# Two-layer encoder trunk with windowed attention, gated recurrence and squared-ReLU feed-forward

A Trainium2 kernel in Tile, and a series of changes to it. Each change is traced through the code, then its result is given.

The kernel runs two sequences of 512 rows through two layers; each layer runs a bidirectional gated recurrence (`hgrn`), windowed attention with a sink, gated output projections, layer norm, a squared-ReLU feed-forward block and a second layer norm. Activations are stored transposed in `Fm` objects of eight `X` tiles, as hi and lo float32r parts, and `mm3` forms an fp32-like product from three TensorE matmuls into one `mm` PSUM bank. ScalarE does activations and many copies, VectorE and GpSimd do elementwise work, and DMAs stream weights through the three-buffer `raw` tag to `w` or `X` tiles and spill head outputs and gates to DRAM. `weave` interleaves the recurrence of one pair of heads with the projections of the next, and the feed-forward loop adds two hidden blocks per trip into the eight `acc` tiles. Semaphores and slot releases come from tracked tile dependences; tiles of one tag take their slots in the code order of their first writes.

## The inputs

The reference program's inputs, by name, type and shape:

~~~text
x_prompt: float32 [1, 512, 1024]
x_sample: float32 [1, 512, 1024]
w_in: float32 [2, 1024, 5376]
att_sink: float32 [2, 8]
hgrn_lb: float32 [2, 2, 512]
hgrn_norm_g: float32 [2, 64]
w_proj_att: float32 [2, 512, 1024]
w_proj_hgrn: float32 [2, 512, 1024]
w_out: float32 [2, 1024, 1024]
ln1_g: float32 [2, 1024]
ln1_b: float32 [2, 1024]
w_ff1: float32 [2, 1024, 4096]
w_ff2: float32 [2, 4096, 1024]
ln2_g: float32 [2, 1024]
ln2_b: float32 [2, 1024]
~~~

## The kernel

This version passes the check below.

~~~python
from contextlib import ExitStack
import numpy as np
import concourse.bass as bass
import concourse.tile as tile
from concourse import mybir
from concourse._compat import with_exitstack
F32 = mybir.dt.float32
F32R = mybir.dt.float32r
U8 = mybir.dt.uint8
AF = mybir.ActivationFunctionType
ALU = mybir.AluOpType
AX = mybir.AxisListType
PSUM = bass.MemoryType.PSUM
DEPTH = 2
D = 1024
SEQ = 512
NG = 2
P = 128
KT = D // P
DFF = 4 * D
ALPHA = (2 * DEPTH) ** 0.25
LN_EPS = 1e-5
RMS_EPS = 1e-6
NEG = -1.0e30
ROPE_THETA = 500000.0
ROPE_DIM = 16
C_AQ, C_AK, C_AV = 0, 512, 640
C_HQ, C_FF, C_FB, C_HI, C_HG = 768, 1280, 1792, 2304, 2816
C_GA, C_GB = 3328, 4352
K_COS, K_SIN, K_MASK, K_ID, K_ONE, K_END = 0, 512, 1024, 1408, 1536, 1664
LEVELS = (1, 2, 4, 8, 16, 32, 64)
SHORT = LEVELS[:5]
CHUNKS = ((0, 1, 2), (3, 2, 1))
M_END = (1 + len(SHORT)) * 32
def shape_constants():
    half = ROPE_DIM // 2
    inv = np.power(
        np.float32(ROPE_THETA),
        -np.arange(0, ROPE_DIM, 2, dtype=np.float32) / np.float32(ROPE_DIM),
    ).astype(np.float32)
    ang = np.arange(SEQ, dtype=np.float32)[None, :] * inv[:, None]
    c = np.zeros((P, K_END), np.float32)
    m = np.zeros((P, M_END), np.float32)
    c[:, K_COS:K_COS + SEQ] = 1.0
    for r in range(P):
        d = r % 64
        if d < ROPE_DIM:
            c[r, K_COS:K_COS + SEQ] = np.cos(ang[d % half])
            c[r, K_SIN:K_SIN + SEQ] = np.sin(ang[d % half]) * (-1.0 if d < half else 1.0)
    q = np.arange(P)[:, None]
    j = np.arange(P)[None, :]
    c[:, K_MASK:K_MASK + P] = np.where(j >= q, 0.0, NEG)
    c[:, K_MASK + 2 * P:K_MASK + 3 * P] = np.where(j <= q, 0.0, NEG)
    c[:, K_ID:K_ID + P] = np.eye(P, dtype=np.float32)
    c[:, K_ONE:K_ONE + P] = np.where(q // 64 == j // 64, 1.0 / 64.0, 0.0)
    s = np.arange(P)[:, None]
    r = s % 32
    i = np.arange(32)[None, :]
    m[:, :32] = r == i
    for n, h in enumerate(SHORT):
        m[:, (n + 1) * 32:(n + 2) * 32] = (r // (2 * h) == i // (2 * h)) & (r // h != i // h)
    return c, m
@with_exitstack
def tile_encoder_trunk(
    ctx: ExitStack,
    tc: tile.TileContext,
    x_prompt, x_sample, w_in, att_sink, hgrn_lb, hgrn_norm_g, w_proj_att, w_proj_hgrn,
    w_out, ln1_g, ln1_b, w_ff1, w_ff2, ln2_g, ln2_b, cst, msk,
    y_prompt, y_sample,
):
    nc = tc.nc
    glob = ctx.enter_context(tc.tile_pool(name="glob", bufs=1))
    psum = ctx.enter_context(tc.tile_pool(name="psum", bufs=4, space=PSUM))
    dram = ctx.enter_context(tc.tile_pool(name="dram", bufs=1, space=bass.MemoryType.DRAM))
    xin = [x_prompt[0], x_sample[0]]
    yout = [y_prompt[0], y_sample[0]]
    x_res = dram.tile([NG * SEQ, D], F32, name="x_res")
    o_sp = [dram.tile([8, P, NG * SEQ], F32, name=f"o_sp{l}") for l in range(DEPTH)]
    gates = [dram.tile([2, KT, P, NG * SEQ], F32, name=f"gates{l}") for l in range(DEPTH)]
    def mm_ps():
        return psum.tile([P, 512], F32, tag="mm", name="mm")
    def sm_ps():
        return psum.tile([P, 512], F32, tag="sm", name="sm")
    def raw_tile():
        return glob.tile([P, 1024], F32, tag="raw", name="raw", bufs=3)
    def w_tile():
        return glob.tile([P, 2, 1024], F32R, tag="w", name="w", bufs=3)
    def slots(pool):
        return lambda: pool.tile([P, 2048], F32R, tag="X", name="X", bufs=8)
    ident = glob.tile([P, P], F32, name="ident")
    nc.scalar.dma_start(ident, cst[:, K_ID:K_ID + P])
    def split(hi, lo, src, eng=None, first=None):
        (first or nc.scalar.copy)(hi, src)
        (eng or nc.gpsimd).tensor_tensor(lo, src, hi.bitcast(F32), op=ALU.subtract)
    def pool_copy(dst, src):
        nc.gpsimd.tensor_scalar(dst, src, 1.0, None, op0=ALU.mult)
    def load_w(srcs, first=None, second=None):
        raw = raw_tile()
        rv = raw.rearrange("p (k n) -> p k n", n=P)
        k = 0
        for s in srcs:
            n = s.shape[0] // P
            nc.sync.dma_start(rv[:, k:k + n, :], s.rearrange("(k p) n -> p k n", p=P))
            k += n
        w = w_tile()
        split(w[:, 0, :k * P], w[:, 1, :k * P], raw[:, :k * P], second, first)
        return w.rearrange("p a (k n) -> p a k n", n=P)
    def mm3(ps, steps):
        n = len(steps)
        for i, (ah, al, bh, bl) in enumerate(steps):
            nc.tensor.matmul(ps, ah, bh, start=(i == 0), stop=False)
            nc.tensor.matmul(ps, ah, bl, start=False, stop=False)
            nc.tensor.matmul(ps, al, bh, start=False, stop=(i == n - 1))
    class Fm:
        def __init__(self, alloc):
            self.t = {
                (g, q, a): alloc().rearrange("p (k t) -> p k t", t=SEQ)
                for g in range(NG) for q in range(2) for a in range(2)
            }
        def at(self, g, k, a):
            return self.t[g, k // 4, a][:, k % 4, :]
        def put(self, j, nat):
            g, t0 = divmod(j * P, SEQ)
            for q in range(2):
                ps = sm_ps()
                for k in range(4):
                    nc.tensor.transpose(
                        ps[:, k * P:(k + 1) * P], nat[:, (4 * q + k) * P:(4 * q + k + 1) * P], ident
                    )
                pv = ps.rearrange("p (k t) -> p k t", t=P)
                hi = self.t[g, q, 0][:, :, t0:t0 + P]
                nc.scalar.copy(hi, pv)
                nc.vector.tensor_tensor(
                    self.t[g, q, 1][:, :, t0:t0 + P], pv, hi.bitcast(F32), op=ALU.subtract
                )
    def project(w, x, g, ks=range(KT)):
        ps = mm_ps()
        mm3(ps, [(w[:, 0, i], w[:, 1, i], x.at(g, k, 0), x.at(g, k, 1)) for i, k in enumerate(ks)])
        return ps
    def layer_norm(y, gb, st):
        s6 = st.tile([P, 2, nc.vector.BN_STATS_DIM], F32, tag="s6", name="s6", bufs=2)
        for n in range(2):
            nc.vector.bn_stats(s6[:, n], y[:, n * 512:(n + 1) * 512])
        mv = st.tile([P, nc.vector.BN_AGGR_DIM], F32, tag="mv", name="mv", bufs=2)
        nc.vector.bn_aggr(mv, s6)
        rs = st.tile([P, 1], F32, tag="rs", name="rs", bufs=2)
        nc.scalar.activation(out=rs, in_=mv[:, 1:2], func=AF.Sqrt, bias=LN_EPS)
        nc.vector.reciprocal(rs, rs)
        nb = st.tile([P, 1], F32, tag="nb", name="nb", bufs=2)
        nc.vector.tensor_scalar(nb, mv[:, 0:1], rs, -1.0, op0=ALU.mult, op1=ALU.mult)
        a, b = y[:, :512], y[:, 512:]
        nc.scalar.activation(out=b, in_=b, func=AF.Identity, bias=nb, scale=rs)
        nc.vector.scalar_tensor_tensor(a, a, mv[:, 0:1], gb[0][0], op0=ALU.subtract, op1=ALU.mult)
        nc.vector.tensor_tensor(b, b, gb[0][1], op=ALU.mult)
        nc.vector.scalar_tensor_tensor(a, a, rs, gb[1][0], op0=ALU.mult, op1=ALU.add)
        nc.gpsimd.tensor_tensor(b, b, gb[1][1], op=ALU.add)
    def gate_maker(l, x, pool):
        todo = [(w, m) for w in range(2) for m in range(KT)]
        def gate(n=1):
            for _ in range(n):
                if not todo:
                    return
                which, m = todo.pop(0)
                c0 = (C_GA, C_GB)[which] + m * P
                w = load_w([w_in[l][:, c0:c0 + P]])
                for g in range(NG):
                    gt = pool.tile([P, SEQ], F32, tag="gt", name="gt", bufs=2)
                    nc.scalar.activation(out=gt, in_=project(w, x, g), func=AF.Sigmoid)
                    nc.sync.dma_start(gates[l][which, m][:, g * SEQ:(g + 1) * SEQ], gt)
                    yield
        return gate
    def hgrn(l, x, gate):
        with tc.tile_pool(name=f"hg{l}", bufs=1) as hp:
            mk = hp.tile([P, M_END], U8, name="mk")
            mk_raw = raw_tile()
            nc.sync.dma_start(mk_raw[:, :M_END], msk)
            nc.vector.tensor_copy(mk, mk_raw[:, :M_END])
            ones = hp.tile([P, P], F32R, name="ones")
            nc.sync.dma_start(mk_raw[:, P * 2:P * 3], cst[:, K_ONE:K_ONE + P])
            nc.vector.tensor_copy(ones, mk_raw[:, P * 2:P * 3])
            bd = [hp.tile([P, 2, SEQ], F32, name=f"bd{g}") for g in range(NG)]
            near = [hp.tile([P, 4, 2, 32], F32, name=f"near{g}") for g in range(NG)]
            at = [hp.tile([P, 4, 2, P], F32, name=f"at{g}") for g in range(NG)]
            st = [hp.tile([P, 2, 3, P], F32, name=f"st{g}") for g in range(NG)]
            for t in bd + near + at + st:
                nc.gpsimd.memset(t, 0.0)
            def t2k(dt=F32):
                return hp.tile([P, SEQ], dt, tag="t2k", name="t2k", bufs=5)
            def prep(p, u):
                for col in (C_FF, C_FB, C_HQ, C_HI, C_HG):
                    if l == 0 and p == 0 and col == C_FF:
                        w = w_first
                    else:
                        w = load_w(
                            [w_in[l][:, col + p * P:col + (p + 1) * P]],
                            *((nc.vector.tensor_copy, nc.vector) if l == 0 and p == 0 and col in (C_FB,) else ()),
                        )
                    for g in range(NG):
                        ps = project(w, x, g)
                        r = u[g]
                        if col in (C_FF, C_FB):
                            d = int(col == C_FB)
                            if not d:
                                r["f"] = hp.tile([P, 2, SEQ], F32, tag="F", name="F", bufs=3)
                                r["k"] = hp.tile([P, 2, SEQ], F32, tag="K", name="K", bufs=4)
                            f = r["f"][:, 1 - d]
                            nc.scalar.activation(out=f, in_=ps, func=AF.Sigmoid)
                            if l:
                                nc.gpsimd.tensor_scalar(
                                    f, f, oml[:, d, p:p + 1], lb[:, d, p:p + 1], op0=ALU.mult, op1=ALU.add
                                )
                            nc.gpsimd.tensor_scalar(r["k"][:, d], f, -1.0, 1.0, op0=ALU.mult, op1=ALU.add)
                        elif col == C_HQ:
                            sg = t2k()
                            nc.scalar.activation(out=sg, in_=ps, func=AF.Sigmoid)
                            q = t2k()
                            nc.vector.scalar_tensor_tensor(
                                q, ps, 0.125, sg, op0=ALU.mult, op1=ALU.mult
                            )
                            r["q"] = hp.tile([P, 2, SEQ], F32, tag="Q", name="Q", bufs=4)
                            nc.vector.tensor_tensor(
                                r["q"], q.unsqueeze(1).to_broadcast([P, 2, SEQ]), r["f"], op=ALU.mult
                            )
                            r["q0"] = q
                        elif col == C_HI:
                            vt = t2k()
                            nc.scalar.copy(vt, ps)
                            ps = sm_ps()
                            for c in range(4):
                                s = slice(c * P, (c + 1) * P)
                                nc.tensor.transpose(ps[:, s], vt[:, s], ident)
                            v = hp.tile([P, 4, P], F32, tag="V", name="V", bufs=2)
                            nc.scalar.copy(v, ps)
                            r["v"] = v
                        else:
                            sg = t2k()
                            nc.scalar.activation(out=sg, in_=ps, func=AF.Sigmoid)
                            hg = hp.tile([P, SEQ], F32, tag="hg", name="hg", bufs=2)
                            nc.vector.tensor_tensor(hg, ps, sg, op=ALU.mult)
                            r["hg"] = hg
                        yield
            def keys(r, h):
                return bass.AP(
                    r["k"].tensor, r["k"].offset, [list(r["k"].ap[0]), [2 * h, SEQ // (2 * h)], [SEQ + h, 2], [1, h]]
                )
            def queries(r, h):
                return bass.AP(
                    r["q"].tensor, r["q"].offset, [list(r["q"].ap[0]), [2 * h, SEQ // (2 * h)], [SEQ + h, 2], [1, h]]
                )
            def spread(g, src):
                for e in range(2):
                    hs = slice(64 * e, 64 * e + 64)
                    dst = bd[g][hs, e, :]
                    if len(src.shape) == 4:
                        dst = dst.rearrange("p (n x h) -> p n x h", x=2, h=src.shape[3])
                    if e:
                        nc.vector.tensor_copy(dst, src[hs])
                    else:
                        nc.scalar.copy(dst, src[hs])
            def quads(g, lhs, swap):
                ps = sm_ps()
                for c in range(4):
                    for i in range(4):
                        o = c * P + 32 * (i ^ swap)
                        nc.tensor.matmul(
                            ps[32 * i:32 * i + 32, c * 64:(c + 1) * 64].rearrange("p (e t) -> p e t", e=2),
                            lhs(c, i), bd[g][:, :, o:o + 32], start=True, stop=True,
                            tile_position=(0, 32 * i),
                        )
                return ps
            def keep(g, ps, n):
                nc.vector.copy_predicated(
                    near[g].rearrange("p c e t -> p (c e) t"),
                    mk[:, n * 32:(n + 1) * 32].unsqueeze(1).to_broadcast([P, 8, 32]),
                    ps[:, :256].rearrange("p (c t) -> p c t", t=32),
                )
            def opening(g, r):
                kd = r["kd"] = hp.tile([P, SEQ], F32, tag="kx", name="kd", bufs=2)
                nc.vector.tensor_tensor(kd, r["k"][:, 0], r["k"][:, 1], op=ALU.add)
                spread(g, r["q0"])
            def diagonal(g, r):
                kd = r["kd"]
                keep(g, quads(g, lambda c, i: kd[:, c * P + 32 * i:c * P + 32 * i + 32], 0), 0)
            def short(g, r, n, h):
                spread(g, queries(r, h))
                kx = hp.tile([P, SEQ], F32, tag="kx", name="kx", bufs=2)
                nc.scalar.copy(kx.rearrange("p (n x h) -> p n x h", x=2, h=h), keys(r, h))
                ps = quads(g, lambda c, i: kx[:, c * P + 32 * i:c * P + 32 * i + 32], 0)
                keep(g, ps, n + 1)
            def middle(g, r):
                spread(g, queries(r, 32))
                ps = quads(
                    g, lambda c, i: r["k"][:, i % 2, c * P + 32 * i:c * P + 32 * i + 32], 1
                )
                A, N = at[g], near[g]
                for i in range(4):
                    hs = slice(32 * i, 32 * i + 32)
                    o = 32 * (i ^ 1)
                    eng = nc.scalar.copy if i % 2 else nc.vector.tensor_copy
                    eng(
                        A[hs, :, :, o:o + 32].rearrange("p c e t -> p (c e) t"),
                        ps[hs, :256].rearrange("p (c t) -> p c t", t=32),
                    )
                    nc.vector.tensor_copy(A[hs, :, :, hs], N[hs])
            def far(g, r):
                spread(g, queries(r, 64))
                ps = sm_ps()
                for c in range(4):
                    for d in range(2):
                        hs = slice(64 * d, 64 * d + 64)
                        o = c * P + 64 * (1 - d)
                        nc.tensor.matmul(
                            ps[hs, c * P:(c + 1) * P].rearrange("p (e t) -> p e t", e=2),
                            r["k"][:, d, c * P + 64 * d:c * P + 64 * d + 64],
                            bd[g][:, :, o:o + 64], start=True, stop=True,
                        )
                for d in range(2):
                    hs = slice(64 * d, 64 * d + 64)
                    nc.scalar.copy(
                        at[g][hs, :, :, 64 - 64 * d:128 - 64 * d].rearrange("p c e t -> p (c e) t"),
                        ps[hs].rearrange("p (c t) -> p c t", t=64),
                    )
            def grow(r, h):
                nb = SEQ // (2 * h)
                t = r["f"]
                qx = queries(r, h)
                tq = bass.AP(
                    t.tensor, t.offset + 1, [list(t.ap[0]), [2, nb], [2 * nb - 1, 2], [0, h]]
                )
                nc.vector.tensor_tensor(qx, qx, tq, op=ALU.mult)
                tv = t.rearrange("p d (n two) -> p d n two", two=2)
                for d in range(2):
                    kv = r["k"][:, d].rearrange("p (n two h) -> p n two h", two=2, h=h)[:, :, d]
                    nc.vector.tensor_tensor(
                        kv, kv, tv[:, 1 - d, :, 1 - d].unsqueeze(2).to_broadcast([P, nb, h]), op=ALU.mult
                    )
                nt = hp.tile([P, 2, nb], F32, tag=f"tot{h}", name="tot", bufs=2)
                nc.vector.tensor_tensor(nt, tv[:, :, :, 0], tv[:, :, :, 1], op=ALU.mult)
                r["f"] = nt
            def turn(g, d, r):
                ps = sm_ps()
                for i, c in enumerate(CHUNKS[d]):
                    nc.tensor.transpose(
                        ps[:, i * P:(i + 1) * P], r["k"][:, d, c * P:(c + 1) * P], ident
                    )
                kn = hp.tile([P, 3, P], F32, tag="kn", name="kn", bufs=2)
                (nc.vector.tensor_copy if d else nc.scalar.copy)(kn, ps[:, :3 * P])
                return kn
            def states(g, d, r, kn):
                S, v = st[g], r["v"]
                ps = sm_ps()
                for i, c in enumerate(CHUNKS[d]):
                    for e in range(2):
                        hs = slice(64 * e, 64 * e + 64)
                        nc.tensor.matmul(
                            ps[hs, i * 64:(i + 1) * 64], kn[:, i, hs], v[:, c, hs], start=True, stop=True
                        )
                for i, c in enumerate(CHUNKS[d]):
                    for e in range(2):
                        hs = slice(64 * e, 64 * e + 64)
                        dst = S[hs, d, i, hs]
                        src = ps[hs, i * 64:(i + 1) * 64]
                        if i == 0:
                            nc.vector.tensor_copy(dst, src)
                        else:
                            nc.vector.scalar_tensor_tensor(
                                dst, S[hs, d, i - 1, hs], r["f"][hs, 1 - d, c:c + 1], src,
                                op0=ALU.mult, op1=ALU.add,
                            )
            def finish(g, r):
                A, S, v = at[g], st[g], r["v"]
                po = sm_ps()
                for c in range(4):
                    s = slice(c * P, (c + 1) * P)
                    near_mm = [
                        (po[64 * e:64 * e + 64, s], v[:, c, 64 * e:64 * e + 64], A[:, c, e]) for e in range(2)
                    ]
                    state_mm = [
                        (po[:, s], S[:, d, i], r["q"][:, 1 - d, s])
                        for d, i in ((0, c - 1), (1, 2 - c)) if i >= 0
                    ]
                    for first, second in ((near_mm, state_mm),) if c % 2 == 0 else ((state_mm, near_mm),):
                        whole = len(first) if first is near_mm else 1
                        for i, (out, lhs, rhs) in enumerate(first):
                            nc.tensor.matmul(out, lhs, rhs, start=(i < whole), stop=False)
                        whole = len(second) if second is near_mm else 1
                        for i, (out, lhs, rhs) in enumerate(second):
                            nc.tensor.matmul(out, lhs, rhs, start=False, stop=(i >= len(second) - whole))
                sq = t2k()
                nc.scalar.activation(out=sq, in_=po, func=AF.Square)
                parts = [t2k(F32R) for _ in range(2)]
                nc.scalar.copy(parts[0], sq)
                nc.vector.tensor_tensor(parts[1], sq, parts[0].bitcast(F32), op=ALU.subtract)
                o = t2k()
                nc.vector.scalar_tensor_tensor(
                    o, po, normg[:, l:l + 1], r["hg"], op0=ALU.mult, op1=ALU.mult
                )
                r["o"], r["sq"] = o, parts
            def norm(p, u):
                rstd = []
                for r in u:
                    pm = sm_ps()
                    for a in range(2):
                        nc.tensor.matmul(pm, ones, r["sq"][a], start=(a == 0), stop=(a == 1))
                    rstd.append(t2k())
                    nc.scalar.activation(out=rstd[-1], in_=pm, func=AF.Ln, bias=RMS_EPS)
                for g, r in enumerate(u):
                    nc.scalar.activation(out=rstd[g], in_=rstd[g], func=AF.Exp, scale=-0.5)
                    nc.vector.tensor_tensor(r["o"], r["o"], rstd[g], op=ALU.mult)
                    nc.sync.dma_start(o_sp[l][4 + p][:, g * SEQ:(g + 1) * SEQ], r["o"])
            def units(p, u, prev):
                for g in range(NG):
                    opening(g, u[g])
                if prev:
                    norm(p - 1, prev)
                for g in range(NG):
                    diagonal(g, u[g])
                yield
                for n, h in enumerate(LEVELS):
                    for g in range(NG):
                        if h < 32:
                            short(g, u[g], n, h)
                        elif h == 32:
                            middle(g, u[g])
                        else:
                            far(g, u[g])
                        grow(u[g], h)
                    yield
                kn = None
                for g in range(NG):
                    for d in range(2):
                        nxt = turn(g, d, u[g])
                        if kn is not None:
                            states(*kn)
                        kn = (g, d, u[g], nxt)
                states(*kn)
                yield
                for g in range(NG):
                    finish(g, u[g])
                yield
            def blank():
                return [dict() for _ in range(NG)]
            u = blank()
            for _ in prep(0, u):
                pass
            prev = None
            for p in range(4):
                nu = blank()
                weave(units(p, u, prev), prep(p + 1, nu) if p < 3 else gate(5))
                prev, u = u, nu
            norm(3, prev)
    def weave(main, fill):
        for _ in main:
            next(fill, None)
        for _ in fill:
            pass
    def attention(l, x, gate):
        with tc.tile_pool(name=f"at{l}", bufs=1) as ap:
            tab = ap.tile([P, K_ID], F32, name="tab")
            nc.sync.dma_start(tab, cst[:, :K_ID])
            cos, sin = tab[:, K_COS:K_COS + SEQ], tab[:, K_SIN:K_SIN + SEQ]
            mask = tab[:, K_MASK:K_MASK + 3 * P]
            part = [ap.tile([P, SEQ], F32, name=f"part{i}") for i in range(2)]
            for t in part:
                nc.gpsimd.memset(t, 0.0)
            next_part = [0]
            def t2k():
                return ap.tile([P, SEQ], F32, tag="t2k", name="t2k", bufs=4)
            def rope_dup(ps, scale):
                q = t2k()
                nc.scalar.activation(out=q, in_=ps, func=AF.Copy, scale=scale)
                pr = part[next_part[0]]
                next_part[0] ^= 1
                for r in range(0, P, 64):
                    nc.sync.dma_start(pr[r:r + 8], q[r + 8:r + 16])
                    nc.sync.dma_start(pr[r + 8:r + 16], q[r:r + 8])
                t = t2k()
                nc.vector.tensor_tensor(t, pr, sin, op=ALU.mult)
                nc.vector.tensor_tensor(q, q, cos, op=ALU.mult)
                dup = []
                for e in range(2):
                    hs, os = slice(64 * e, 64 * e + 64), slice(64 - 64 * e, 128 - 64 * e)
                    z = ap.tile([P, SEQ], F32, tag="dup", name="dup", bufs=6)
                    nc.vector.tensor_tensor(z[hs], q[hs], t[hs], op=ALU.add)
                    nc.sync.dma_start(z[os], z[hs])
                    dup.append(z)
                return dup
            kst, vn, qst = {}, {}, {}
            def prep_k():
                w = load_w([w_in[l][:, C_AK:C_AK + P]])
                for g in range(NG):
                    for e, z in enumerate(rope_dup(project(w, x, g), 1.0)):
                        for a in range(2):
                            kst[g, e, a] = ap.tile([P, SEQ], F32R, name=f"kst{g}{e}{a}")
                        nc.scalar.copy(kst[g, e, 0], z)
                        nc.vector.tensor_tensor(
                            kst[g, e, 1], z, kst[g, e, 0].bitcast(F32), op=ALU.subtract
                        )
            def prep_v():
                w = load_w([w_in[l][:, C_AV:C_AV + P]])
                for g in range(NG):
                    vt = t2k()
                    nc.scalar.copy(vt, project(w, x, g))
                    ps = sm_ps()
                    for c in range(4):
                        s = slice(c * P, (c + 1) * P)
                        nc.tensor.transpose(ps[:, s], vt[:, s], ident)
                    vn[g] = ap.tile([P, 4, P], F32, name=f"vn{g}")
                    nc.scalar.copy(vn[g], ps)
            def prep_q(p):
                w = load_w([w_in[l][:, C_AQ + p * P:C_AQ + (p + 1) * P]])
                for g in range(NG):
                    qst[p, g] = []
                    for e, z in enumerate(rope_dup(project(w, x, g), 0.125)):
                        t = ap.tile([P, SEQ], F32R, tag="qs", name="qs", bufs=8)
                        nc.scalar.copy(t, z)
                        os = slice(64 - 64 * e, 128 - 64 * e)
                        nc.vector.tensor_tensor(t[os], z[os], t[os].bitcast(F32), op=ALU.subtract)
                        qst[p, g].append(t)
            def span(b):
                k0, k1 = max(b - 1, 0), min(b + 2, 4)
                return k0, k1, (k1 - k0) * P
            def scores(p, g):
                kv, qs = p // 2, qst[p, g]
                m = ap.tile([P, 3, 8], F32, tag="m", name="m", bufs=2)
                den = ap.tile([P, 2, 8], F32, tag="den", name="den", bufs=2)
                sc = {}
                for e in range(2):
                    h = l * 8 + 2 * p + e
                    for b in range(4):
                        k0, k1, n = span(b)
                        i = 4 * e + b
                        ps = sm_ps()
                        for a in range(2):
                            nc.tensor.matmul(
                                ps[:, :n], qs[e][:, b * P:(b + 1) * P],
                                kst[g, kv, a][:, k0 * P:k1 * P], start=(a == 0), stop=(a == 1),
                            )
                        s = ap.tile([P, 3 * P], F32, tag="s", name="s", bufs=16)
                        mo = (k0 - b + 1) * P
                        nc.vector.tensor_tensor_reduce(
                            s[:, :n], ps[:, :n], mask[:, mo:mo + n], 1.0,
                            sink[:, h:h + 1], ALU.add, ALU.max, m[:, 0, i:i + 1],
                        )
                        sc[e, b] = s
                nc.vector.tensor_scalar(m[:, 1], m[:, 0], -1.0, None, op0=ALU.mult)
                for e in range(2):
                    h = l * 8 + 2 * p + e
                    es = slice(4 * e, 4 * e + 4)
                    nc.vector.tensor_scalar(m[:, 2, es], m[:, 1, es], sink[:, h:h + 1], None, op0=ALU.add)
                nc.scalar.activation(out=m[:, 2], in_=m[:, 2], func=AF.Exp)
                for b in range(4):
                    n = span(b)[2]
                    for e in range(2):
                        i = 4 * e + b
                        nc.scalar.activation(
                            out=sc[e, b][:, :n], in_=sc[e, b][:, :n], func=AF.Exp,
                            bias=m[:, 1, i:i + 1], accum_out=den[:, 0, i:i + 1],
                        )
                nc.vector.tensor_tensor(den[:, 0], den[:, 0], m[:, 2], op=ALU.add)
                nc.vector.reciprocal(den[:, 1], den[:, 0])
                return sc, den
            def values(p, g, sc, den):
                kv = p // 2
                po = sm_ps()
                def turn(b):
                    n = span(b)[2]
                    pts = []
                    for e in range(2):
                        i = 4 * e + b
                        s = sc[e, b]
                        nc.vector.tensor_scalar(
                            s[:, :n], s[:, :n], den[:, 1, i:i + 1], None, op0=ALU.mult
                        )
                        ps = sm_ps()
                        for c in range(0, n, P):
                            nc.tensor.transpose(ps[:, c:c + P], s[:, c:c + P], ident)
                        pt = ap.tile([P, 3 * P], F32, tag="pt", name="pt", bufs=4)
                        nc.scalar.copy(pt[:, :n], ps[:, :n])
                        pts.append(pt)
                    return pts
                def weigh(b, pts):
                    k0, k1, n = span(b)
                    for c in range(k1 - k0):
                        for e in range(2):
                            nc.tensor.matmul(
                                po[64 * e:64 * e + 64, b * P:(b + 1) * P],
                                vn[g][:, k0 + c, 64 * kv:64 * kv + 64], pts[e][:, c * P:(c + 1) * P],
                                start=(c == 0), stop=(c == k1 - k0 - 1),
                            )
                pts = turn(0)
                for b in range(4):
                    nxt = turn(b + 1) if b < 3 else None
                    weigh(b, pts)
                    pts = nxt
                o = ap.tile([P, SEQ], F32, tag="o", name="o", bufs=2)
                nc.scalar.copy(o, po)
                nc.sync.dma_start(o_sp[l][p][:, g * SEQ:(g + 1) * SEQ], o)
            fill = gate(16)
            prep_k()
            prep_q(0)
            prep_v()
            next(fill, None)
            todo = [(p, g) for p in range(4) for g in range(NG)]
            live = {}
            for i, (p, g) in enumerate(todo):
                if i == 0:
                    live[0] = scores(p, g)
                if g == 0 and p < 3:
                    prep_q(p + 1)
                if i + 1 < len(todo):
                    live[i + 1] = scores(*todo[i + 1])
                values(p, g, *live.pop(i))
            for _ in fill:
                pass
    xpool = tc.tile_pool(name="X0", bufs=1)
    a_tile = slots(xpool.__enter__())
    xT = Fm(a_tile)
    with tc.tile_pool(name="x0", bufs=1) as x0:
        xs = []
        for j in range(8):
            if j == 4:
                w_first = load_w([w_in[0][:, C_FF:C_FF + P]], pool_copy)
            t = x0.tile([P, D], F32, name=f"x0{j}")
            g, r = divmod(j, 4)
            (nc.scalar if j % 2 else nc.sync).dma_start(t, xin[g][r * P:(r + 1) * P, :])
            xs.append(t)
        for j in range(8):
            xT.put(j, xs[j])
    sink = glob.tile([P, DEPTH * 8], F32, name="sink")
    nc.sync.dma_start(
        sink, att_sink.rearrange("l h -> (l h)").unsqueeze(0).to_broadcast([P, DEPTH * 8])
    )
    normg = glob.tile([P, DEPTH], F32, name="normg")
    for h in range(2):
        nc.sync.dma_start(normg[64 * h:64 * h + 64, :], hgrn_norm_g.rearrange("l e -> e l"))
    lb = glob.tile([P, 2, 4], F32, name="lb")
    oml = glob.tile([P, 2, 4], F32, name="oml")
    def lower_bounds():
        lbraw = raw_tile()[:, :DEPTH * 8].rearrange("p (l d q) -> p l d q", l=DEPTH, d=2)
        for l in range(DEPTH):
            for d in range(2):
                nc.sync.dma_start(lbraw[:, l, d, :], hgrn_lb[l, d].rearrange("(p q) -> q p", q=P))
        lmx = glob.tile([P, 2, 4], F32, name="lmx")
        lex = glob.tile([P, 2, 2, 4], F32, name="lex")
        nc.vector.tensor_tensor(lmx, lbraw[:, 0], lbraw[:, 1], op=ALU.max)
        for l in range(DEPTH):
            nc.vector.tensor_tensor(lex[:, l], lbraw[:, l], lmx, op=ALU.subtract)
        nc.scalar.activation(out=lex, in_=lex, func=AF.Exp)
        nc.vector.tensor_tensor(lmx, lex[:, 0], lex[:, 1], op=ALU.add)
        nc.vector.reciprocal(lmx, lmx)
        nc.vector.tensor_tensor(lb, lex[:, 1], lmx, op=ALU.mult)
        nc.vector.tensor_scalar(oml, lb, -1.0, 1.0, op0=ALU.mult, op1=ALU.add)
    def x_rows(l, j):
        g, r = divmod(j, 4)
        if l == 0:
            return xin[g][r * P:(r + 1) * P, :]
        return x_res[j * P:(j + 1) * P, :]
    for l in range(DEPTH):
        last = l == DEPTH - 1
        with tc.tile_pool(name=f"gt{l}", bufs=1) as gpool:
            gate = gate_maker(l, xT, gpool)
            hgrn(l, xT, gate)
            if not last:
                lower_bounds()
            attention(l, xT, gate)
        w_hg = [load_w([w_proj_hgrn[l][:, m * P:(m + 1) * P]]) for m in range(2)]
        oT = Fm(a_tile)
        for k in (4, 5, 6, 7, 0, 1, 2, 3):
            raw = raw_tile()
            nc.sync.dma_start(raw, o_sp[l][k])
            for g in range(NG):
                src = raw[:, g * SEQ:(g + 1) * SEQ]
                hi = oT.at(g, k, 0)
                nc.scalar.copy(hi, src)
                nc.vector.tensor_tensor(oT.at(g, k, 1), src, hi.bitcast(F32), op=ALU.subtract)
        xnext = tc.tile_pool(name=f"X{l + 1}", bufs=1, side=("right", "left")[l % 2])
        c_tile = slots(xnext.__enter__())
        with tc.tile_pool(name=f"ff{l}", bufs=1) as fp:
            def acc_tile():
                return fp.tile([P, D], F32, tag="acc", name="acc", bufs=8)
            def t512():
                return fp.tile([P, 512], F32, tag="t512", name="t512", bufs=5)
            mx = Fm(c_tile)
            branch = []
            for which, wp, ks in ((1, w_proj_hgrn, range(4, 8)), (0, w_proj_att, range(4))):
                for m_ in range(KT):
                    if which and m_ < len(w_hg):
                        w = w_hg[m_]
                    else:
                        w = load_w([wp[l][:, m_ * P:(m_ + 1) * P]])
                    if which:
                        branch.append(acc_tile())
                    for g in range(NG):
                        s = slice(g * SEQ, (g + 1) * SEQ)
                        gt = t512()
                        nc.sync.dma_start(gt, gates[l][which, m_][:, s])
                        ps = project(w, oT, g, ks)
                        b = branch[m_][:, s]
                        if which:
                            nc.vector.tensor_tensor(b, ps, gt, op=ALU.mult)
                            continue
                        nc.vector.tensor_tensor(gt, ps, gt, op=ALU.mult)
                        nc.vector.tensor_tensor(b, b, gt, op=ALU.add)
                        hi = mx.at(g, m_, 0)
                        nc.scalar.copy(hi, b)
                        nc.vector.tensor_tensor(mx.at(g, m_, 1), b, hi.bitcast(F32), op=ALU.subtract)
            def load_rows(src, eng=None, early=False):
                raw = raw_tile()
                nc.sync.dma_start(raw, src)
                t = w_tile() if early else a_tile().rearrange("p (a n) -> p a n", a=2)
                split(t[:, 0], t[:, 1], raw, eng)
                return t
            def load_ln(gain, bias):
                gb = []
                for v in (gain, bias):
                    hs = []
                    for n in range(2):
                        t = t512()
                        nc.sync.dma_start(
                            t, v[l, n * 512:(n + 1) * 512].unsqueeze(0).to_broadcast([P, 512])
                        )
                        hs.append(t)
                    gb.append(hs)
                return gb
            wo = [load_rows(w_out[l][k * P:(k + 1) * P, :], (nc.vector, nc.gpsimd)[k % 2]) for k in range(KT)]
            gb = load_ln(ln1_g, ln1_b)
            acc = []
            x1 = Fm(c_tile)
            lead = 2
            pend = {}
            def out_proj(j, n, k):
                if k == 0:
                    pend[j, n] = mm_ps()
                g, r = divmod(j, 4)
                ts = slice(r * P, (r + 1) * P)
                h = slice(n * 512, (n + 1) * 512)
                mh, ml = mx.at(g, k, 0)[:, ts], mx.at(g, k, 1)[:, ts]
                wh, wl = wo[k][:, 0, h], wo[k][:, 1, h]
                nc.tensor.matmul(pend[j, n], mh, wh, start=(k == 0), stop=False)
                nc.tensor.matmul(pend[j, n], ml, wh, start=False, stop=False)
                nc.tensor.matmul(pend[j, n], mh, wl, start=False, stop=(k == KT - 1))
            for j in range(8):
                y = acc_tile()
                nc.sync.dma_start(y, x_rows(l, j))
                if j == 0:
                    for k in range(KT):
                        for i in range(lead):
                            for n in range(2):
                                out_proj(i, n, k)
                for n in range(2):
                    h = slice(n * 512, (n + 1) * 512)
                    if j >= lead:
                        for k in range(KT):
                            out_proj(j, n, k)
                    nc.vector.scalar_tensor_tensor(
                        y[:, h], y[:, h], ALPHA, pend.pop((j, n)), op0=ALU.mult, op1=ALU.add
                    )
                layer_norm(y, gb, fp)
                acc.append(y)
                if j >= 4:
                    x1.put(j - 4, acc[j - 4])
            for j in range(8 - 4, 8):
                x1.put(j, acc[j])
            def ff1(f):
                w = load_w([w_ff1[l][:, f * P:(f + 1) * P]])
                hd = a_tile().rearrange("p (a g t) -> p a g t", a=2, g=NG)
                for g in range(NG):
                    ps = project(w, x1, g)
                    t = t512()
                    nc.scalar.activation(out=t, in_=ps, func=AF.Relu)
                    nc.vector.tensor_tensor(t, t, t, op=ALU.mult)
                    nc.scalar.copy(hd[:, 0, g], t)
                    nc.vector.tensor_tensor(
                        hd[:, 1, g], t, hd[:, 0, g].bitcast(F32), op=ALU.subtract
                    )
                return hd
            def ff2(j, fs, hid, w2, first):
                g, r = divmod(j, 4)
                ts = slice(r * P, (r + 1) * P)
                for n in range(2):
                    h = slice(n * 512, (n + 1) * 512)
                    ps = mm_ps()
                    mm3(ps, [
                        (hid[f][:, 0, g, ts], hid[f][:, 1, g, ts], w2[f][:, 0, h], w2[f][:, 1, h])
                        for f in fs
                    ])
                    nc.vector.scalar_tensor_tensor(
                        acc[j][:, h], acc[j][:, h], ALPHA if first else 1.0, ps,
                        op0=ALU.mult, op1=ALU.add,
                    )
            def load_w2(f, eng=None, early=False):
                return load_rows(w_ff2[l][f * P:(f + 1) * P, :], eng, early)
            NF = DFF // P
            hid, w2 = {}, {}
            for f in (0, 1):
                hid[f] = ff1(f)
                w2[f] = load_w2(f)
            for f0 in range(0, NF - 4, 2):
                nxt = (f0 + 2, f0 + 3)
                for f in nxt:
                    hid[f] = ff1(f)
                if f0 < NF - 6:
                    for f in nxt:
                        w2[f] = load_w2(f)
                for j in range(8):
                    ff2(j, (f0, f0 + 1), hid, w2, f0 == 0)
            fs = tuple(range(NF - 4, NF))
            for f in fs[2:]:
                hid[f] = ff1(f)
            for f in fs:
                w2[f] = load_w2(f, (nc.vector, nc.gpsimd)[f % 2], f < fs[2])
            gb = load_ln(ln2_g, ln2_b)
            if not last:
                xT = Fm(c_tile)
            def close(j):
                layer_norm(acc[j], gb, fp)
                g, r = divmod(j, 4)
                if last:
                    for n in range(2):
                        h = slice(n * 512, (n + 1) * 512)
                        (nc.sync, nc.scalar)[n].dma_start(yout[g][r * P:(r + 1) * P, h], acc[j][:, h])
                else:
                    nc.sync.dma_start(x_res[j * P:(j + 1) * P, :], acc[j])
                    xT.put(j, acc[j])
            for j in range(8):
                ff2(j, fs, hid, w2, False)
                if j >= 3:
                    close(j - 3)
            for j in range(8 - 3, 8):
                close(j)
        xpool.__exit__(None, None, None)
        xpool, a_tile = xnext, c_tile
    xpool.__exit__(None, None, None)
_INS = ['x_prompt', 'x_sample', 'w_in', 'att_sink', 'hgrn_lb', 'hgrn_norm_g', 'w_proj_att',
        'w_proj_hgrn', 'w_out', 'ln1_g', 'ln1_b', 'w_ff1', 'w_ff2', 'ln2_g', 'ln2_b']
_OUTS = [((1, 512, 1024), 'float32'), ((1, 512, 1024), 'float32')]
def kernel(**inputs):
    import numpy as _np
    import concourse.bacc as _bacc
    import concourse.tile as _tile
    from concourse import mybir as _mybir
    from concourse.bass_utils import run_bass_kernel_spmd as _run
    nc = _bacc.Bacc("TRN2", target_bir_lowering=False, num_devices=1)
    arrays, args = {}, []
    named = [(name, _np.ascontiguousarray(inputs[name])) for name in _INS]
    named += list(zip(("cst", "msk"), shape_constants()))
    for name, a in named:
        arrays[f"in_{name}_dram"] = a
        args.append(nc.dram_tensor(f"in_{name}_dram", a.shape, _mybir.dt.from_np(a.dtype), kind="ExternalInput").ap())
    for i, (shape, dtype) in enumerate(_OUTS):
        dt = _mybir.dt.from_np(_np.dtype(dtype))
        args.append(nc.dram_tensor(f"out_{i}_dram", shape, dt, kind="ExternalOutput").ap())
    with _tile.TileContext(nc) as tc:
        tile_encoder_trunk(tc, *args)
    r = _run(nc, [arrays], core_ids=[0])
    got = tuple(r.results[0][f"out_{i}_dram"] for i in range(len(_OUTS)))
    return got
~~~

## The check

Each version is built for the chip and then run in the instruction-level simulator with its race detector on. The run must end, and the outputs must be finite and agree with the reference within bounds. A version can fail by a data race (a PSUM bank conflict among them), a semaphore race, a deadlock, NaN or inf, wrong values, a read of memory that it has not written, or a refusal by the build. The simulator fills memory that was never written with NaN and refuses most reads of bytes that still belong to an earlier tile. Tile gives a tile its slot at its first write; tiles of one tag take their slots in the order in which the code first writes them, while other ready work may be reordered; a deadlock over slots is found when the kernel is built.

## Change 1, to the kernel above

~~~diff
--- before.py
+++ after.py
@@ -813,7 +813,7 @@
             gb = load_ln(ln2_g, ln2_b)
             if not last:
                 xT = Fm(c_tile)
-            def close(j):
+            for j in range(8):
                 layer_norm(acc[j], gb, fp)
                 g, r = divmod(j, 4)
                 if last:
@@ -823,12 +823,6 @@
                 else:
                     nc.sync.dma_start(x_res[j * P:(j + 1) * P, :], acc[j])
                     xT.put(j, acc[j])
-            for j in range(8):
-                ff2(j, fs, hid, w2, False)
-                if j >= 3:
-                    close(j - 3)
-            for j in range(8 - 3, 8):
-                close(j)
         xpool.__exit__(None, None, None)
         xpool, a_tile = xnext, c_tile
     xpool.__exit__(None, None, None)
~~~

The change turns the body of `close` into a plain loop over `j` and removes the loops that called `ff2(j, fs, hid, w2, False)` and `close`. Two things are to be checked: whether `acc[j]` holds the contribution of every `f` in `range(NF)` when `layer_norm` reads it, and whether `xT` gets its `c_tile` slots once the last reader of `x1` is done.

`for f0 in range(0, NF - 4, 2)` with `NF` equal to 32 takes `f0` from 0 to 26. Its calls `ff2(j, (f0, f0 + 1), hid, w2, f0 == 0)` add blocks 0 to 27 to each `acc[j]`, the first of them also applying `ALPHA`. Blocks 28 to 31 form `fs`: their `hid[f]` tiles are computed and their `w2[f]` tiles loaded. The line that multiplied these and added them to `acc[j]` is the removed `ff2(j, fs, hid, w2, False)`. So `layer_norm(acc[j], gb, fp)` reads a sum with 28 of 32 blocks, short of 512 of the 4096 hidden features.

`Fm(c_tile)` makes eight tiles and the `X` tag has eight slots, all held by `x1`. The last readers of `x1` are the matmuls of `project(w, x1, g)` in `ff1(31)`, which stand before `xT.put(0, acc[0])` and need nothing from `xT`. They finish, the slots are released, and `xT` gets them.

The slots hold, but the feed-forward sum is incomplete in both layers, so the normalised rows stored to `x_res` and `yout` are wrong.

Verdict: it gives wrong values.

Result: the version gave wrong values.

~~~text
output 0 (1, 512, 1024): relative error 2.457e-01 (under 2e-2 is asked for); farthest at (0, 331, 944): 0.633959949016571 for -0.5964257121086121
output 1 (1, 512, 1024): relative error 2.439e-01 (under 2e-2 is asked for); farthest at (0, 276, 324): 0.32693615555763245 for 1.5330045223236084
~~~

## Change 2, to the kernel above

~~~diff
--- before.py
+++ after.py
@@ -144,16 +144,17 @@
         mv = st.tile([P, nc.vector.BN_AGGR_DIM], F32, tag="mv", name="mv", bufs=2)
         nc.vector.bn_aggr(mv, s6)
         rs = st.tile([P, 1], F32, tag="rs", name="rs", bufs=2)
-        nc.scalar.activation(out=rs, in_=mv[:, 1:2], func=AF.Sqrt, bias=LN_EPS)
+        nc.vector.tensor_scalar(rs, mv[:, 1:2], LN_EPS, None, op0=ALU.add)
+        nc.scalar.activation(out=rs, in_=rs, func=AF.Sqrt)
         nc.vector.reciprocal(rs, rs)
         nb = st.tile([P, 1], F32, tag="nb", name="nb", bufs=2)
         nc.vector.tensor_scalar(nb, mv[:, 0:1], rs, -1.0, op0=ALU.mult, op1=ALU.mult)
         a, b = y[:, :512], y[:, 512:]
         nc.scalar.activation(out=b, in_=b, func=AF.Identity, bias=nb, scale=rs)
+        nc.gpsimd.tensor_tensor(b, b, gb[0][1], op=ALU.mult)
+        nc.gpsimd.tensor_tensor(b, b, gb[1][1], op=ALU.add)
         nc.vector.scalar_tensor_tensor(a, a, mv[:, 0:1], gb[0][0], op0=ALU.subtract, op1=ALU.mult)
-        nc.vector.tensor_tensor(b, b, gb[0][1], op=ALU.mult)
         nc.vector.scalar_tensor_tensor(a, a, rs, gb[1][0], op0=ALU.mult, op1=ALU.add)
-        nc.gpsimd.tensor_tensor(b, b, gb[1][1], op=ALU.add)
     def gate_maker(l, x, pool):
         todo = [(w, m) for w in range(2) for m in range(KT)]
         def gate(n=1):
@@ -563,8 +564,8 @@
             def values(p, g, sc, den):
                 kv = p // 2
                 po = sm_ps()
-                def turn(b):
-                    n = span(b)[2]
+                for b in range(4):
+                    k0, k1, n = span(b)
                     pts = []
                     for e in range(2):
                         i = 4 * e + b
@@ -573,14 +574,13 @@
                             s[:, :n], s[:, :n], den[:, 1, i:i + 1], None, op0=ALU.mult
                         )
                         ps = sm_ps()
-                        for c in range(0, n, P):
-                            nc.tensor.transpose(ps[:, c:c + P], s[:, c:c + P], ident)
+                        for c in range(k1 - k0):
+                            nc.tensor.transpose(
+                                ps[:, c * P:(c + 1) * P], s[:, c * P:(c + 1) * P], ident
+                            )
                         pt = ap.tile([P, 3 * P], F32, tag="pt", name="pt", bufs=4)
                         nc.scalar.copy(pt[:, :n], ps[:, :n])
                         pts.append(pt)
-                    return pts
-                def weigh(b, pts):
-                    k0, k1, n = span(b)
                     for c in range(k1 - k0):
                         for e in range(2):
                             nc.tensor.matmul(
@@ -588,11 +588,6 @@
                                 vn[g][:, k0 + c, 64 * kv:64 * kv + 64], pts[e][:, c * P:(c + 1) * P],
                                 start=(c == 0), stop=(c == k1 - k0 - 1),
                             )
-                pts = turn(0)
-                for b in range(4):
-                    nxt = turn(b + 1) if b < 3 else None
-                    weigh(b, pts)
-                    pts = nxt
                 o = ap.tile([P, SEQ], F32, tag="o", name="o", bufs=2)
                 nc.scalar.copy(o, po)
                 nc.sync.dma_start(o_sp[l][p][:, g * SEQ:(g + 1) * SEQ], o)
@@ -758,9 +753,7 @@
                     )
                 layer_norm(y, gb, fp)
                 acc.append(y)
-                if j >= 4:
-                    x1.put(j - 4, acc[j - 4])
-            for j in range(8 - 4, 8):
+            for j in range(8):
                 x1.put(j, acc[j])
             def ff1(f):
                 w = load_w([w_ff1[l][:, f * P:(f + 1) * P]])
@@ -810,10 +803,12 @@
                 hid[f] = ff1(f)
             for f in fs:
                 w2[f] = load_w2(f, (nc.vector, nc.gpsimd)[f % 2], f < fs[2])
+            for j in range(8):
+                ff2(j, fs, hid, w2, False)
             gb = load_ln(ln2_g, ln2_b)
             if not last:
                 xT = Fm(c_tile)
-            def close(j):
+            for j in range(8):
                 layer_norm(acc[j], gb, fp)
                 g, r = divmod(j, 4)
                 if last:
@@ -823,12 +818,6 @@
                 else:
                     nc.sync.dma_start(x_res[j * P:(j + 1) * P, :], acc[j])
                     xT.put(j, acc[j])
-            for j in range(8):
-                ff2(j, fs, hid, w2, False)
-                if j >= 3:
-                    close(j - 3)
-            for j in range(8 - 3, 8):
-                close(j)
         xpool.__exit__(None, None, None)
         xpool, a_tile = xnext, c_tile
     xpool.__exit__(None, None, None)
~~~

The change unrolls the software pipelining in `values`, `x1.put` and the closing `ff2` loop into sequential loops, and in `layer_norm` moves the epsilon add to VectorE and the gain step of `b` to GpSimd, where its bias step already ran. Two things are to be checked: whether `x1` and `xT` still get `c_tile` slots in code order, and whether `po` accumulates each block correctly with `sm` tiles written between.

The `X` tag has eight slots and each `Fm` fills them. `mx` is last read by `out_proj`, whose calls all lie in the loop over `j`; `x1.put(j, acc[j])` now starts after that loop. `x1` is last read in `ff1(31)`, ahead of `xT.put`. None of these readers needs a tile of the next `Fm`, so each set is released before the next is granted. `ff2(j, fs, hid, w2, False)` stands once, before any closing `layer_norm`, so `acc[j]` holds all 32 blocks; the two GpSimd steps on `b` follow the `Identity` step through tracked dependences.

`po` is 2 KiB wide, one bank of its own; each transpose `ps` lies in another `sm` slot and needs only its copy into `pt`. For a given `b`, head `e` accumulates on partitions `64 * e` to `64 * e + 63` with `start=(c == 0)`. The Trainium skill's page "PSUM — Partial Sum Buffer" states that a starting matmul clears written bits, not data, in its bank and only on the quadrants it writes. The two heads use different quadrants, and block `b` has had its last matmul before block `b + 1` starts.

Verdict: it passes the check.

Result: the version passed the check.

## Change 3, on top of change 2

~~~diff
--- before.py
+++ after.py
@@ -103,7 +103,7 @@
             nc.sync.dma_start(rv[:, k:k + n, :], s.rearrange("(k p) n -> p k n", p=P))
             k += n
         w = w_tile()
-        split(w[:, 0, :k * P], w[:, 1, :k * P], raw[:, :k * P], second, first)
+        split(w[:, 0, :k * P], w[:, 1, :k * P], raw[:, :k * P])
         return w.rearrange("p a (k n) -> p a k n", n=P)
     def mm3(ps, steps):
         n = len(steps)
@@ -147,14 +147,14 @@
         nc.vector.tensor_scalar(rs, mv[:, 1:2], LN_EPS, None, op0=ALU.add)
         nc.scalar.activation(out=rs, in_=rs, func=AF.Sqrt)
         nc.vector.reciprocal(rs, rs)
-        nb = st.tile([P, 1], F32, tag="nb", name="nb", bufs=2)
-        nc.vector.tensor_scalar(nb, mv[:, 0:1], rs, -1.0, op0=ALU.mult, op1=ALU.mult)
-        a, b = y[:, :512], y[:, 512:]
-        nc.scalar.activation(out=b, in_=b, func=AF.Identity, bias=nb, scale=rs)
-        nc.gpsimd.tensor_tensor(b, b, gb[0][1], op=ALU.mult)
-        nc.gpsimd.tensor_tensor(b, b, gb[1][1], op=ALU.add)
-        nc.vector.scalar_tensor_tensor(a, a, mv[:, 0:1], gb[0][0], op0=ALU.subtract, op1=ALU.mult)
-        nc.vector.scalar_tensor_tensor(a, a, rs, gb[1][0], op0=ALU.mult, op1=ALU.add)
+        for n in range(2):
+            h = slice(n * 512, (n + 1) * 512)
+            nc.vector.scalar_tensor_tensor(
+                y[:, h], y[:, h], mv[:, 0:1], gb[0][n], op0=ALU.subtract, op1=ALU.mult
+            )
+            nc.vector.scalar_tensor_tensor(
+                y[:, h], y[:, h], rs, gb[1][n], op0=ALU.mult, op1=ALU.add
+            )
     def gate_maker(l, x, pool):
         todo = [(w, m) for w in range(2) for m in range(KT)]
         def gate(n=1):
~~~

The change makes `load_w` ignore `first` and `second` and always use the default engines of `split`, and rewrites `layer_norm` as two `scalar_tensor_tensor` steps per half without `nb`. Two things are to be checked: whether both halves of `y` equal the centred value times gain and `rs` plus bias, and whether `w_first` still receives a correct hi and lo pair from `raw`.

`bn_stats` reads both 512-column halves of `y` before either is rewritten, and `bn_aggr` puts mean and variance in `mv`. `rs` becomes the variance plus `LN_EPS`, its `Sqrt`, then its reciprocal. For each `n` the first `scalar_tensor_tensor` gives (y − mean) · `gb[0][n]`, the second multiplies by `rs` and adds `gb[1][n]`. `load_ln` builds `gb[0]` from the gain and `gb[1]` from the bias, entry `n` holding columns `n * 512` to `n * 512 + 511`. Both halves thus equal centred value times gain and `rs`, plus bias. `mv` and `rs` are separate tiles, so rewriting half 0 leaves half 1's scalars intact.

`w_first` comes from one source of 1024 rows, so `k` ends at 8 and the slices cover all 1024 columns of `raw`. With `first` and `eng` left as None, `split` rounds `raw` into `w[:, 0]` by `nc.scalar.copy`, and GpSimd writes `src` minus `hi.bitcast(F32)` into `w[:, 1]`. All operands are in SBUF, and the read of `hi` after ScalarE's write is a tracked dependence. The pair sums to the source, up to the rounding of the lo part, whichever engine rounds, and `project` reads exactly these eight blocks.

Verdict: it passes the check.

Result: the version passed the check.

## Change 4, on top of change 2

~~~diff
--- before.py
+++ after.py
@@ -629,23 +629,22 @@
     normg = glob.tile([P, DEPTH], F32, name="normg")
     for h in range(2):
         nc.sync.dma_start(normg[64 * h:64 * h + 64, :], hgrn_norm_g.rearrange("l e -> e l"))
+    lbraw = glob.tile([P, DEPTH, 2, 4], F32, name="lbraw")
+    for l in range(DEPTH):
+        for d in range(2):
+            nc.sync.dma_start(lbraw[:, l, d, :], hgrn_lb[l, d].rearrange("(p q) -> q p", q=P))
     lb = glob.tile([P, 2, 4], F32, name="lb")
     oml = glob.tile([P, 2, 4], F32, name="oml")
-    def lower_bounds():
-        lbraw = raw_tile()[:, :DEPTH * 8].rearrange("p (l d q) -> p l d q", l=DEPTH, d=2)
-        for l in range(DEPTH):
-            for d in range(2):
-                nc.sync.dma_start(lbraw[:, l, d, :], hgrn_lb[l, d].rearrange("(p q) -> q p", q=P))
-        lmx = glob.tile([P, 2, 4], F32, name="lmx")
-        lex = glob.tile([P, 2, 2, 4], F32, name="lex")
-        nc.vector.tensor_tensor(lmx, lbraw[:, 0], lbraw[:, 1], op=ALU.max)
-        for l in range(DEPTH):
-            nc.vector.tensor_tensor(lex[:, l], lbraw[:, l], lmx, op=ALU.subtract)
-        nc.scalar.activation(out=lex, in_=lex, func=AF.Exp)
-        nc.vector.tensor_tensor(lmx, lex[:, 0], lex[:, 1], op=ALU.add)
-        nc.vector.reciprocal(lmx, lmx)
-        nc.vector.tensor_tensor(lb, lex[:, 1], lmx, op=ALU.mult)
-        nc.vector.tensor_scalar(oml, lb, -1.0, 1.0, op0=ALU.mult, op1=ALU.add)
+    lmx = glob.tile([P, 2, 4], F32, name="lmx")
+    lex = glob.tile([P, 2, 2, 4], F32, name="lex")
+    nc.vector.tensor_tensor(lmx, lbraw[:, 0], lbraw[:, 1], op=ALU.max)
+    for l in range(DEPTH):
+        nc.vector.tensor_tensor(lex[:, l], lbraw[:, l], lmx, op=ALU.subtract)
+    nc.scalar.activation(out=lex, in_=lex, func=AF.Exp)
+    nc.vector.tensor_tensor(lmx, lex[:, 0], lex[:, 1], op=ALU.add)
+    nc.vector.reciprocal(lmx, lmx)
+    nc.vector.tensor_tensor(lb, lex[:, 1], lmx, op=ALU.mult)
+    nc.vector.tensor_scalar(oml, lb, -1.0, 1.0, op0=ALU.mult, op1=ALU.add)
     def x_rows(l, j):
         g, r = divmod(j, 4)
         if l == 0:
@@ -656,8 +655,6 @@
         with tc.tile_pool(name=f"gt{l}", bufs=1) as gpool:
             gate = gate_maker(l, xT, gpool)
             hgrn(l, xT, gate)
-            if not last:
-                lower_bounds()
             attention(l, xT, gate)
         w_hg = [load_w([w_proj_hgrn[l][:, m * P:(m + 1) * P]]) for m in range(2)]
         oT = Fm(a_tile)
@@ -812,9 +809,7 @@
                 layer_norm(acc[j], gb, fp)
                 g, r = divmod(j, 4)
                 if last:
-                    for n in range(2):
-                        h = slice(n * 512, (n + 1) * 512)
-                        (nc.sync, nc.scalar)[n].dma_start(yout[g][r * P:(r + 1) * P, h], acc[j][:, h])
+                    nc.sync.dma_start(yout[g][r * P:(r + 1) * P, :], acc[j])
                 else:
                     nc.sync.dma_start(x_res[j * P:(j + 1) * P, :], acc[j])
                     xT.put(j, acc[j])
~~~

The change gives `lbraw` its own `glob` tile, computes `lb` and `oml` before the layer loop instead of after the first `hgrn`, and stores each final `acc[j]` with one DMA. Two things are to be checked: whether `glob` with the added `lbraw` fits in SBUF beside the other pools, and whether `lb` and `oml` hold finished values when the second layer's `hgrn` reads them.

`lbraw` holds 2 · 2 · 4 fp32 values, 64 bytes per partition. `glob` then has `ident` 512, `raw` 12,288, `w` 24,576 and 320 for its seven small tiles: 37,696. In the feed-forward stage two `X` sets take 131,072 and `acc` with `t512` 43,008, which makes 211,776. The Trainium skill's page "SBUF — State Buffer" leaves about 208 KiB, so about 1,000 bytes remain for the double-buffered `s6`, `mv`, `rs` and `nb`, a few floats each. In `hgrn` one `X` set, `hp` and the gate pool bring the sum to 211,392. Both stages fit, and the pool of `attention` is smaller than `hp`.

Four DMAs fill `lbraw`; VectorE forms `lmx` and `lex`, ScalarE applies `Exp`, and VectorE ends with `lb` and `oml`. Their reader is `nc.gpsimd.tensor_scalar(` under `if l:`, which runs in layer 1 only. Every link is a tracked read after write, so a semaphore orders it, and each tile is the only one of its tag, so no other tile takes its bytes. The single store of `acc[j]` covers the same 1024 columns as the two half stores.

Verdict: it passes the check.

Result: the version passed the check.

## Change 5, to the kernel above

~~~diff
--- before.py
+++ after.py
@@ -29,9 +29,9 @@
 C_GA, C_GB = 3328, 4352
 K_COS, K_SIN, K_MASK, K_ID, K_ONE, K_END = 0, 512, 1024, 1408, 1536, 1664
 LEVELS = (1, 2, 4, 8, 16, 32, 64)
-SHORT = LEVELS[:5]
+SHORT = LEVELS[1:5]
 CHUNKS = ((0, 1, 2), (3, 2, 1))
-M_END = (1 + len(SHORT)) * 32
+M_END = len(SHORT) * 32
 def shape_constants():
     half = ROPE_DIM // 2
     inv = np.power(
@@ -56,9 +56,8 @@
     s = np.arange(P)[:, None]
     r = s % 32
     i = np.arange(32)[None, :]
-    m[:, :32] = r == i
     for n, h in enumerate(SHORT):
-        m[:, (n + 1) * 32:(n + 2) * 32] = (r // (2 * h) == i // (2 * h)) & (r // h != i // h)
+        m[:, n * 32:(n + 1) * 32] = (r // (2 * h) == i // (2 * h)) & (r // h != i // h)
     return c, m
 @with_exitstack
 def tile_encoder_trunk(
@@ -186,6 +185,37 @@
                 nc.gpsimd.memset(t, 0.0)
             def t2k(dt=F32):
                 return hp.tile([P, SEQ], dt, tag="t2k", name="t2k", bufs=5)
+            def pairs(r, vt):
+                ox = hp.tile([P, SEQ], F32, tag="ox", name="ox", bufs=2)
+                for n in range(2):
+                    w = t2k()
+                    if n:
+                        swapped = bass.AP(
+                            r["k"].tensor, r["k"].offset + SEQ + 1,
+                            [list(r["k"].ap[0]), [2, SEQ // 2], [-SEQ - 1, 2]],
+                        )
+                        nc.vector.tensor_tensor(
+                            w.rearrange("p (n x) -> p n x", x=2), queries(r, 1)[:, :, :, 0], swapped, op=ALU.mult
+                        )
+                    else:
+                        nc.vector.tensor_tensor(w, r["k"][:, 0], r["k"][:, 1], op=ALU.add)
+                        nc.vector.tensor_tensor(w, w, r["q0"], op=ALU.mult)
+                    hi, lo = t2k(F32R), w.bitcast(F32R)
+                    nc.scalar.copy(hi, w)
+                    nc.vector.tensor_tensor(lo, w, hi.bitcast(F32), op=ALU.subtract)
+                    ps = sm_ps()
+                    nc.tensor.matmul(ps, ones, hi, start=True, stop=False)
+                    nc.tensor.matmul(ps, ones, lo, start=False, stop=True)
+                    if n:
+                        v = bass.AP(vt.tensor, vt.offset + 1, [list(vt.ap[0]), [2, SEQ // 2], [-1, 2]])
+                        nc.vector.scalar_tensor_tensor(
+                            w.rearrange("p (n x) -> p n x", x=2), ps.rearrange("p (n x) -> p n x", x=2),
+                            64.0, v, op0=ALU.mult, op1=ALU.mult,
+                        )
+                        nc.gpsimd.tensor_tensor(ox, ox, w, op=ALU.add)
+                    else:
+                        nc.vector.scalar_tensor_tensor(ox, ps, 64.0, vt, op0=ALU.mult, op1=ALU.mult)
+                r["ox"] = ox
             def prep(p, u):
                 for col in (C_FF, C_FB, C_HQ, C_HI, C_HG):
                     if l == 0 and p == 0 and col == C_FF:
@@ -201,7 +231,7 @@
                         if col in (C_FF, C_FB):
                             d = int(col == C_FB)
                             if not d:
-                                r["f"] = hp.tile([P, 2, SEQ], F32, tag="F", name="F", bufs=3)
+                                r["f"] = hp.tile([P, 2, SEQ], F32, tag="F", name="F", bufs=2)
                                 r["k"] = hp.tile([P, 2, SEQ], F32, tag="K", name="K", bufs=4)
                             f = r["f"][:, 1 - d]
                             nc.scalar.activation(out=f, in_=ps, func=AF.Sigmoid)
@@ -232,6 +262,7 @@
                             v = hp.tile([P, 4, P], F32, tag="V", name="V", bufs=2)
                             nc.scalar.copy(v, ps)
                             r["v"] = v
+                            pairs(r, vt)
                         else:
                             sg = t2k()
                             nc.scalar.activation(out=sg, in_=ps, func=AF.Sigmoid)
@@ -274,19 +305,12 @@
                     mk[:, n * 32:(n + 1) * 32].unsqueeze(1).to_broadcast([P, 8, 32]),
                     ps[:, :256].rearrange("p (c t) -> p c t", t=32),
                 )
-            def opening(g, r):
-                kd = r["kd"] = hp.tile([P, SEQ], F32, tag="kx", name="kd", bufs=2)
-                nc.vector.tensor_tensor(kd, r["k"][:, 0], r["k"][:, 1], op=ALU.add)
-                spread(g, r["q0"])
-            def diagonal(g, r):
-                kd = r["kd"]
-                keep(g, quads(g, lambda c, i: kd[:, c * P + 32 * i:c * P + 32 * i + 32], 0), 0)
             def short(g, r, n, h):
                 spread(g, queries(r, h))
                 kx = hp.tile([P, SEQ], F32, tag="kx", name="kx", bufs=2)
                 nc.scalar.copy(kx.rearrange("p (n x h) -> p n x h", x=2, h=h), keys(r, h))
                 ps = quads(g, lambda c, i: kx[:, c * P + 32 * i:c * P + 32 * i + 32], 0)
-                keep(g, ps, n + 1)
+                keep(g, ps, n)
             def middle(g, r):
                 spread(g, queries(r, 32))
                 ps = quads(
@@ -386,14 +410,15 @@
                         whole = len(second) if second is near_mm else 1
                         for i, (out, lhs, rhs) in enumerate(second):
                             nc.tensor.matmul(out, lhs, rhs, start=False, stop=(i >= len(second) - whole))
+                o = t2k()
+                nc.vector.tensor_tensor(o, po, r["ox"], op=ALU.add)
                 sq = t2k()
-                nc.scalar.activation(out=sq, in_=po, func=AF.Square)
+                nc.scalar.activation(out=sq, in_=o, func=AF.Square)
                 parts = [t2k(F32R) for _ in range(2)]
                 nc.scalar.copy(parts[0], sq)
                 nc.vector.tensor_tensor(parts[1], sq, parts[0].bitcast(F32), op=ALU.subtract)
-                o = t2k()
                 nc.vector.scalar_tensor_tensor(
-                    o, po, normg[:, l:l + 1], r["hg"], op0=ALU.mult, op1=ALU.mult
+                    o, o, normg[:, l:l + 1], r["hg"], op0=ALU.mult, op1=ALU.mult
                 )
                 r["o"], r["sq"] = o, parts
             def norm(p, u):
@@ -410,13 +435,11 @@
                     nc.sync.dma_start(o_sp[l][4 + p][:, g * SEQ:(g + 1) * SEQ], r["o"])
             def units(p, u, prev):
                 for g in range(NG):
-                    opening(g, u[g])
+                    grow(u[g], 1)
                 if prev:
                     norm(p - 1, prev)
-                for g in range(NG):
-                    diagonal(g, u[g])
                 yield
-                for n, h in enumerate(LEVELS):
+                for n, h in enumerate(LEVELS[1:]):
                     for g in range(NG):
                         if h < 32:
                             short(g, u[g], n, h)
~~~

The change replaces the diagonal and level-1 score steps with `pairs`, which `prep` runs to build `ox` for `finish` to add, and cuts `F` to two buffers. Two things are to be checked: whether `sm`, `t2k`, `V` and `ox` slots can all be granted in code order while `prep(p + 1)` interleaves with `units(p)`, and whether `ox` equals the dropped terms.

`units(0, ...)` now yields nine times: after `grow(u[g], 1)`, after each of six levels, after `states`, after `finish`. `weave` runs one step of `prep(1, nu)` after each, so its `C_HI` step for g = 0 follows `far`, the one for g = 1 follows `states`, and both precede `finish`.

At g = 0 the transposes fill one `sm` tile, whose copy into `v` needs a `V` slot; unit 0 holds both until `finish`. In `pairs`, the n = 0 `ps` can drain only into `ox`, and unit 0 holds both `ox` slots until `nc.vector.tensor_tensor(o, po, r["ox"], op=ALU.add)`. The n = 1 `ps` drains into `w` and frees its slot. Two `sm` slots are stuck; `turn` and `states` pass through the others. At g = 1 two more stick: four of four. Its n = 1 `ps` cannot be granted, `po` in `finish` comes later in `sm` order, and without `po` neither `V` nor `ox` is released. The circle is closed.

The values of `ox` are right: `ones` holds 1/64, `64.0` restores the head sum, and `swapped` pairs each query with its neighbour's key.

Verdict: it deadlocks.

Result: the version deadlocked.

~~~text
DeadlockException: Deadlock detected!
Tile V_1168 (needed by I-1169, InstTensorCopy from kernel.py::263) is waiting for a slot of tag 'V' (without tag= or offset=, a tile's tag is its name) of pool 'hg0' (bufs=2); all of that tag's slots are held by V_475, V_530.
Tile ox_1170 (needed by I-1180, InstTensorScalarPtr from kernel.py::217) is waiting for a slot of tag 'ox' (without tag= or offset=, a tile's tag is its name) of pool 'hg0' (bufs=2); all of that tag's slots are held by ox_477, ox_532.
Tile sm_1317 (needed by I-1318, InstMatmult from kernel.py::207) is waiting for a slot of tag 'sm' (without tag= or offset=, a tile's tag is its name) of pool 'psum' (bufs=4); all of that tag's slots are held by sm_1163, sm_1177, sm_1294, sm_1308.
[cut]
~~~
